# A change to a kernel

A Trainium2 kernel in Tile. Each change is traced through the code before it is run; then its result is given, and at the end why.

## The inputs

From the reference program:

~~~python
D_MODEL = 2048
BATCH = 1
SEQ = 512
DEPTH = 1
MIX_WIDTH = D_MODEL
ATTN_HEADS = 8
HEAD_DIM = 128
ATTN_WIDTH = ATTN_HEADS * HEAD_DIM
LRU_HEADS = 8
LRU_WIDTH = MIX_WIDTH - ATTN_WIDTH
LRU_BLOCK = LRU_WIDTH // LRU_HEADS
CONV_WIDTH = 4
LRU_C = 8.0
D_FF = 4 * D_MODEL
Q_BLOCK = 128
N_MOD = 6
IN_COLS = 3 * ATTN_WIDTH + 2 * LRU_WIDTH
EPS = 1e-6
kernel_name = "hymba_stickbreak_rglru_sqrelu_adaln"
_drawn_inputs = setup_inputs
def setup_inputs(seed: int = 0) -> dict:
    key = jax.random.key(seed)
    ks = jax.random.split(key, 24)
    f32 = jnp.float32
    nrm = lambda k, shape, s: jax.random.normal(k, shape, f32) * s
    u = jax.random.uniform(ks[11], (DEPTH, LRU_WIDTH), f32, 0.9, 0.999)
    a_base = u ** (1.0 / LRU_C)
    lru_lambda = jnp.log(a_base) - jnp.log1p(-a_base)
    return {
        "x": nrm(ks[0], (BATCH, SEQ, D_MODEL), 1.0),
        "c": nrm(ks[1], (BATCH, D_MODEL), 1.0),
        "w_ada": nrm(ks[2], (DEPTH, D_MODEL, N_MOD * D_MODEL), 0.5 * D_MODEL ** -0.5),
        "b_ada": nrm(ks[3], (DEPTH, N_MOD * D_MODEL), 0.02),
        "g_norm_mix": 1.0 + nrm(ks[4], (DEPTH, D_MODEL), 0.02),
        "w_in": nrm(ks[5], (DEPTH, D_MODEL, IN_COLS), D_MODEL ** -0.5),
        "w_conv": nrm(ks[6], (DEPTH, CONV_WIDTH, LRU_WIDTH), CONV_WIDTH ** -0.5),
        "b_conv": nrm(ks[7], (DEPTH, LRU_WIDTH), 0.02),
        "w_rg_a": nrm(ks[8], (DEPTH, LRU_HEADS, LRU_BLOCK, LRU_BLOCK), LRU_BLOCK ** -0.5),
        "b_rg_a": nrm(ks[9], (DEPTH, LRU_WIDTH), 0.02),
        "w_rg_x": nrm(ks[10], (DEPTH, LRU_HEADS, LRU_BLOCK, LRU_BLOCK), LRU_BLOCK ** -0.5),
        "b_rg_x": nrm(ks[12], (DEPTH, LRU_WIDTH), 0.02),
        "lru_lambda": lru_lambda,
        "g_attn_out": 1.0 + nrm(ks[13], (DEPTH, ATTN_WIDTH), 0.02),
        "g_lru_out": 1.0 + nrm(ks[14], (DEPTH, LRU_WIDTH), 0.02),
        "w_out": nrm(ks[15], (DEPTH, MIX_WIDTH, D_MODEL), MIX_WIDTH ** -0.5),
        "g_norm_mlp": 1.0 + nrm(ks[16], (DEPTH, D_MODEL), 0.02),
        "w_mlp_in": nrm(ks[17], (DEPTH, D_MODEL, D_FF), D_MODEL ** -0.5),
        "w_mlp_out": nrm(ks[18], (DEPTH, D_FF, D_MODEL), D_FF ** -0.5),
        "g_norm_final": 1.0 + nrm(ks[19], (D_MODEL,), 0.02),
    }
def setup_inputs(seed=0):
    import zlib
    import numpy as np
    out = dict(_drawn_inputs(seed))
    spreads = {}
    factors = {'g_norm_mix': 8.0,
     'b_conv': 4.353,
     'b_rg_a': 37.388,
     'b_rg_x': 30.725,
     'g_attn_out': 105.027,
     'g_lru_out': 111.875,
     'g_norm_mlp': 17.925,
     'g_norm_final': 24.5}
    for name, (base, spread) in spreads.items():
        noise = np.random.default_rng([zlib.crc32(name.encode()), seed]).standard_normal(out[name].shape)
        drawn = base * np.exp(spread * noise) if base else spread * noise
        out[name] = __import__('jax').numpy.asarray(drawn.astype(out[name].dtype))
    for name, factor in factors.items():
        out[name] = (out[name] * factor).astype(out[name].dtype)
    return out
~~~

## The kernel

This version passes the check below. Parts that the changes do not touch are left out, as marked.

~~~python
import itertools
import math
from contextlib import ExitStack
import concourse.bass as bass
import concourse.tile as tile
from concourse import bass_isa
from concourse import mybir
from concourse._compat import with_exitstack
F32 = mybir.dt.float32
F32R = mybir.dt.float32r
AF = mybir.ActivationFunctionType
ALU = mybir.AluOpType
PSUM = bass.MemoryType.PSUM
P = 128
S = 512
D = 2048
NK = D // P
HEADS = 8
AW = 1024
DFF = 8192
EPS = 1e-6
QSCALE = 128.0 ** -0.5
C_BADA = 0
C_GMIX = 96
C_GMLP = 112
C_GFIN = 128
C_GATT = 144
C_GLRU = 152
C_CONV = 160
C_BCONV = 192
C_BRA = 200
C_BRX = 208
C_LAM = 216
NPK = 224
SH1, SC1, GT1, SH2, SC2, GT2 = range(6)
URGENT = 150
EVAC = 88
BUFS = {"cb": 2, "a": 64, "ga": 4, "n": 5}
COLS = {
# ... lines 40 to 42 left out
STAGES = {
# ... lines 44 to 48 left out
BANKS = ["mm"] * 4 + ["z"] * 3 + ["o"]
BANKS2 = ["o"] + ["z"] * 3 + ["mm"] * 4
PBUFS = {"mm": 4, "z": 3, "o": 1}
# ... lines 52 to 65 left out
):
    nc = tc.nc
    sp = ctx.enter_context(tc.tile_pool(name="sp", bufs=1))
    region = {side: ctx.enter_context(ExitStack()) for side in ("right", "left")}
    pools, split_tag = {}, itertools.cycle(["w4"] * 4 + ["w5"])
    def stage(name):
        side, tags = STAGES[name]
        for tag in [t for t, (_, _, s) in pools.items() if s == side]:
            del pools[tag]
        region[side].close()
        pool = region[side].enter_context(tc.tile_pool(name=name, bufs=1, reuse_waits="tile", side=side))
        for tag, bufs in tags.items():
            pools[tag] = pool, bufs, side
            new(tag)
    pp = ctx.enter_context(tc.tile_pool(name="pp", bufs=1, space=PSUM))
    dp = ctx.enter_context(tc.tile_pool(name="dp", bufs=1, space=bass.MemoryType.DRAM))
    count = [0]
    def T(tag, dt=F32, cols=None):
        return new(next(split_tag) if tag == "w4" else tag, dt, cols)
    def new(tag, dt=F32, cols=None):
        count[0] += 1
        pool, bufs = (sp, BUFS[tag]) if tag in BUFS else pools[tag][:2]
        return pool.tile([P, cols or COLS[tag]], dt, tag=tag, name=f"{tag}_{count[0]}", bufs=bufs)
    def bank(tag):
        count[0] += 1
        return pp.tile([P, S], F32, tag=tag, name=f"ps_{tag}_{count[0]}", bufs=PBUFS[tag])
    def const(cols, name, dt=F32):
        return sp.tile([P, cols], dt, tag=name, name=name)
# ... lines 94 to 96 left out
    mm = nc.tensor.matmul
    def f32(ap):
        return ap.bitcast(F32)
    def low(out, full, high):
        tt(out=out, in0=full, in1=f32(high), op=ALU.subtract)
    def split(full, tag):
        h = T(tag, F32R)
        act(h, full, AF.Copy)
        lo = T(tag, F32R)
        low(lo, full, h)
        return h, lo
# ... lines 108 to 116 left out
    def col(base, j):
        return vec[:, base + j : base + j + 1]
# ... lines 119 to 142 left out
    def later(ins):
        return tc.keep_in_program_order(ins)
    def mod(m, j):
        return mods[:, m * NK + j : m * NK + j + 1]
    class Rows:
        def __init__(self, *ms):
            self.todo = [(m * NK + j, q) for m in ms for j in range(NK) for q in range(2)]
            self.tiles = {}
        def load(self, n, tags):
            queue = nc.sync if tags is MID else nc.sync if tags is LATE else nc.sync
            for _ in range(n):
                if self.todo and tags:
                    i, q = self.todo.pop(0)
                    t = T(next(tags))[:, :1024]
                    later(queue.dma_start(t, w_adaT[i * P : (i + 1) * P, q * 1024 : (q + 1) * 1024]))
                    self.tiles[i, q] = t
# ... lines 159 to 179 left out
    MID = itertools.cycle(["x"])
    LATE = itertools.cycle(["x", "tt"])
# ... lines 182 to 199 left out
        def __init__(self, ap, tok):
            self.ap, self.tok = ap, tok
        def __getitem__(self, at):
            assert at[1] == self.tok
            return self.ap
    def mm3(out, wh, wl, ah, al, start, stop, pin=False, **kw):
        first = mm(out, wh, ah, start=start, stop=False, **kw)
        if pin:
            later(first)
        mm(out, wh, al, start=False, stop=False, **kw)
        mm(out, wl, ah, start=False, stop=stop, **kw)
    def blk(o):
        return slice(o * P, (o + 1) * P)
    class Lane:
        def __init__(self):
            self.queue, self.wait = [], 0.0
        def add(self, *gens):
            self.queue += gens
        def next(self):
            if not self.queue:
                return False
            try:
                self.wait += next(self.queue[0]) or 0.0
            except StopIteration:
                self.queue.pop(0)
            return True
        def run(self, dt):
            self.wait -= dt
            while self.wait <= 1e-6 and self.next():
                pass
            if not self.queue:
                self.wait = max(self.wait, 0.0)
        def drain(self):
            while self.next():
                pass
            self.wait = 0.0
    bg, bgl, bg2 = Lane(), Lane(), Lane()
    def tick(dt=1.0):
        for lane in (bg, bgl, bg2):
            lane.run(dt)
    def ending(load, step, ks, done, dt=0.5):
        w = [load(k) for k in ks]
        for o in range(4):
            for k, w_ in zip(ks, w):
                step(k, w_, [o])
            done(o)
            tick(dt)
    def group(banks, ks, src, operand, done, begun=(0, None)):
        def step(k, w, os=range(4)):
            for o in os:
                mm3(banks[o], w[0][:, blk(o)], w[1][:, blk(o)], *operand(k), k == ks[0], k == ks[-1])
        for i, k in enumerate(ks[:-2]):
            if i == begun[0] and begun[1]:
                begun[1]()
            step(k, weights(src(k)))
            tick()
        ending(lambda k: weights(src(k)), step, ks[-2:], done)
    def rnorm(*args):
        return list(rnorm_steps(*args))[1]
# ... lines 259 to 281 left out
    def add_square(acc, src, tmp, first):
        if first:
            act(acc, src, AF.Square)
        else:
            act(tmp, src, AF.Square)
            tt(out=acc, in0=acc, in1=tmp, op=ALU.add)
    XR, XG = 3 * AW, 4 * AW
    acc = T("n")
    xs, xhl, hT = {}, {}, {}
    def load_x(k):
        xs[k] = T("a")
        with tc.high_priority(offset=XPRI):
            ins = nc.sync.dma_start(xs[k], xT[blk(k), :])
            if k == 0:
                later(ins)
        add_square(acc, xs[k], T("n"), k == 0)
    def prep1(k, tags):
        rows.row(SC1, k, tags)
        g = gm1[:, k : k + 1]
        stt(out=g, in0=mod(SC1, k), scalar=1.0, in1=col(C_GMIX, k), op0=ALU.add, op1=ALU.mult)
        h, lo = T("a", F32R), T("a", F32R)
        act(h, xs[k], AF.Copy, scale=g)
        stt(out=lo, in0=xs[k], scalar=g, in1=f32(h), op0=ALU.mult, op1=ALU.subtract)
        xhl[k] = h, lo
    def prep2(k):
        rows.row(SH1, k, EARLY)
        t = xs[k]
        stt(out=t, in0=t, scalar=gm1[:, k : k + 1], in1=r1, op0=ALU.mult, op1=ALU.mult)
        h, lo = T("a", F32R), T("a", F32R)
        act(h, t, AF.Identity, bias=mod(SH1, k))
        stt(out=lo, in0=t, scalar=mod(SH1, k), in1=f32(h), op0=ALU.add, op1=ALU.subtract)
        hT[k] = (h, lo)
    def copy(i, out, src):
        if i % 2:
            act(out, src, AF.Copy)
        else:
            nc.vector.tensor_copy(out, src)
    AHEAD, XPRI = 3, 42
    def weights1(k, halves=(0, 1)):
        return [weights(w_in[blk(k), XR + i * 512 : XR + (i + 1) * 512], tag="a", urgent=min(k * 28, URGENT), pin=True) for i in halves]
    RPRI = 250
    EARLY = itertools.cycle(["x", "tt"] * 3 + ["x"])
# ... lines 324 to 363 left out
    def src_v(k, h0, n):
        return w_in[blk(k), 2 * AW + h0 * P : 2 * AW + (h0 + n) * P]
    def qk_evac(bs, h0, os=range(4)):
        for b in os:
            h, lo = T("a", F32R), T("a", F32R)
            s = QSCALE if b < 2 else 1.0
            with tc.high_priority(offset=EVAC):
                act(h, bs[b], AF.Copy, scale=s)
                stt(out=lo, in0=bs[b], scalar=s, in1=f32(h), op0=ALU.mult, op1=ALU.subtract)
            qk[(b // 2, h0 + b % 2)] = (h, lo)
    def v_mm(bs, w, k, os=range(4)):
        ah, al = hT[k]
        for o, b in ((o, b) for o in os for b in (o % 2 * 2, o % 2 * 2 + 1)):
            wh, wl = (t[:, o // 2 * 256 : o // 2 * 256 + 256] for t in w)
            out = bs[o][:, (b % 2) * 256 : (b % 2) * 256 + 256]
            st = k == 0 and b % 2 == 0
            mm(out, ah[:, blk(b)], wh, start=st, stop=False, skip_group_check=True)
            mm(out, al[:, blk(b)], wh, start=False, stop=False, skip_group_check=True)
            mm(out, ah[:, blk(b)], wl, start=False, stop=k == NK - 1, skip_group_check=True)
    def v_evac(bs, h0, os=range(4)):
        for o in os:
            p, b = o // 2, o % 2
            h, lo = T("a", F32R), T("a", F32R)
            with tc.high_priority(offset=EVAC):
                act(h, bs[o], AF.Copy)
                tt(out=lo, in0=bs[o], in1=f32(h), op=ALU.subtract)
            for j in range(2):
                for hd in range(2):
                    c = slice(j * 256 + hd * P, j * 256 + (hd + 1) * P)
                    vt[(h0 + 2 * p + hd, 2 * b + j)] = (h[:, c], lo[:, c])
# ... lines 394 to 403 left out
    def qk_group(h0, begun=(0, None)):
        bs = [bank("mm") for _ in range(4)]
        group(bs, range(NK), lambda k: src_qk[blk(k), :, h0 * P : (h0 + 2) * P], lambda k: hT[k], lambda o: qk_evac(bs, h0, [o]), begun)
    def v_group(h0):
        bs = [bank("mm") for _ in range(4)]
        load, step = lambda k: weights(src_v(k, h0, 4)), lambda k, w, os: v_mm(bs, w, k, os)
        for k in range(NK - 2):
            step(k, load(k), range(4))
            tick()
        ending(load, step, range(NK - 2, NK), lambda o: v_evac(bs, h0, [o]))
# ... lines 414 to 492 left out
    def lru_out(o0):
        for o in range(o0, o0 + 4):
            act(xg_t[o], xg_t[o], AF.Gelu_apprx_tanh)
        yield 1.0
        for o in range(o0, o0 + 4):
            g = xg_t[o]
            tt(out=g, in0=conv_y[o], in1=g, op=ALU.mult)
            add_square(acc_l, g, T("n"), o == 0)
            yield 1.0
    acc_a = T("n")
    AT = {0: (0, 0), 1: (1, 0), 3: (1, 384), 2: (2, 0)}
    TB = [(0, 512), (512, 512), (1024, 256)]
    def cols(j, t0):
        b, off = AT[j]
        return slice(off + t0 - P * j, off + S - P * j)
    def tcols(j, t0):
        b, off = AT[j]
        return slice(TB[b][0] + off + t0 - P * j, TB[b][0] + off + S - P * j)
# ... lines 511 to 552 left out
    def values(hd, w, wh, wl):
        ob = bank("o")
        for j in range(4):
            vh, vl = vt[(hd, j)]
            c = tcols(j, P * j)
            mm3(ob[:, P * j :], vh, vl, wh[:, c], wl[:, c], j == 0, j == 3, pin=j == 0)
        o = T("a")
        act(o, ob, AF.Copy)
        add_square(acc_a, o, w[:, :S], hd == 0)
        o_t.append(o)
    D1, D2, D3 = 5.0, 1.0, 2.66
    def pair(h0):
        a = scores(h0)
        yield D1
        a = shares(*a)
        yield D2
        b = scores(h0 + 1)
        yield D3
        values(h0, *a)
        yield D1 - D3
        b = shares(*b)
        yield D2 + D3
        values(h0 + 1, *b)
        yield 0.0
    ready = set()
    def adas(m):
        for j in range(NK):
            if tags2[0] is MID:
                rows2.row(m, j, MID)
                yield pace[0]
            else:
                for q in range(2):
                    rows2.row(m, j, LATE, q)
                    yield pace[0] / 2
        ready.add(m)
    pace = [3.2]
    def ensure(m):
        while m not in ready:
            assert bg2.next()
    mixed = {}
    def mix(k, src, gcol, r):
        stt(out=src, in0=src, scalar=gcol, in1=r, op0=ALU.mult, op1=ALU.mult)
        mixed[k] = split(src, "a")
    def attn_mix():
        r_a = rnorm([acc_a], AW, None)
        yield 2.0
        for o in range(HEADS):
            mix(o, o_t[o], col(C_GATT, o), r_a)
            yield 1.6
    def lru_mix():
        r_l = rnorm([acc_l], AW, None)
        yield 0.93
        for o in range(HEADS):
            mix(HEADS + o, xg_t[o], col(C_GLRU, o), r_l)
            yield 0.42
    def xg_group(o0, tags):
        bs = [bank(t) for t in tags]
        def evac(b):
            t = T("a")
            copy(b, t, bs[b])
            xg_t[o0 + b] = t
        group(bs, range(NK), lambda k: w_in[blk(k), XG + o0 * P : XG + (o0 + 4) * P], lambda k: hT[k], evac)
    bgl.add(lru_shift(), *[conv(o) for o in range(4)])
    bg.add(pair(0))
    qk_group(2)
    bg.drain()
    bg.add(pair(2))
    bg2.add(adas(GT1), adas(SC2), adas(SH2))
    v_group(4)
    bg.drain()
    pace[0] = 1.6
    def recurrence():
        pace[0] = 3.2
        bgl.add(*[gates(o) for o in range(4)], scans(range(4)), *[conv(o) for o in range(4, 8)])
    qk_group(4, (8, recurrence))
    bg.add(pair(4))
    qk_group(6, (8, lambda: bgl.add(*[gates(o) for o in range(4, 8)], scans(range(4, 8)))))
    bg.drain()
    bg.add(pair(6))
    xg_group(0, BANKS[:4])
    bg.drain()
    bgl.drain()
    bg.add(attn_mix())
    bgl.add(lru_out(0))
    tags2[0] = LATE
    rows2.load(5, LATE)
    xg_group(4, BANKS[4:])
    bg.drain()
    bgl.add(lru_out(4))
    bgl.add(lru_mix())
    x1 = {}
    acc1 = T("n")
    ALL = slice(0, S)
    def product(bs, src, operand, ks, tok, first=None, last=None, held=None, keep=None, each=None, part=None, urgent=URGENT):
        first = ks[0] if first is None else first
        last = ks[-1] if last is None else last
        w = {}
        def chunk(bs, k, os=range(4)):
            (wh, wl), (ah, al) = w[k], operand(k)
            for o in os:
                mm3(
                    bs[o][:, tok], wh[:, blk(o)], wl[:, blk(o)], ah[:, tok], al[:, tok], k == first, k == last,
                    skip_group_check=True,
                )
        for k in ks:
            if held is not None and k in held:
                wh, wl = held[k]
            else:
                wh, wl = weights(src(k), keep and keep.get(k), urgent)
                if keep and k in keep:
                    held[k] = (wh, wl)
            w[k] = wh, wl
            if each is None:
                chunk(bs, k)
                tick()
        if each is not None:
            for o in range(len(bs)):
                for i, k in enumerate(ks):
                    part(o, i)
                    chunk(bs, k, [o])
                    tick(0.25)
                each(o)
    def out_src(g):
        return lambda k: w_out[blk(k), g * 512 : (g + 1) * 512]
    def out_evac(outs, g, tok, held=None):
        for o in range(4):
            k = g * 4 + o
            if k not in x1:
                x1[k] = T("a")
            if held:
                xr_ = held[o // 2][:, o % 2 * S : (o % 2 + 1) * S]
            else:
                xr_ = T("n")
                nc.sync.dma_start(xr_[:, tok], xT[blk(k), tok])
            t = x1[k][:, tok]
            stt(out=t, in0=outs[o], scalar=mod(GT1, k), in1=xr_[:, tok], op0=ALU.mult, op1=ALU.add)
            add_square(acc1[:, tok], t, xr_[:, tok], k == 0)
    A_, L_ = list(range(HEADS)), list(range(HEADS, NK))
    mx = lambda k: mixed[k]
    b0, b1 = [bank(t) for t in BANKS[:4]], [bank(t) for t in BANKS[4:]]
    pace[0] = 2.2
    product(b0, out_src(0), mx, A_, ALL, 0, NK - 1)
    product(b1, out_src(1), mx, A_, ALL, 0, NK - 1)
    bgl.drain()
    pace[0] = 2.2
    product(b0, out_src(0), mx, L_, ALL, 0, NK - 1)
    ensure(GT1)
    out_evac(b0, 0, ALL)
    product(b1, out_src(1), mx, L_, ALL, 0, NK - 1)
    out_evac(b1, 1, ALL)
    b0 = [bank(t) for t in BANKS[:4]]
    product(b0, out_src(2), mx, A_, ALL, last=NK - 1)
    ensure(SC2)
    ensure(SH2)
    stage("sums")
    product(b0, out_src(2), mx, L_, ALL, first=0)
    out_evac(b0, 2, ALL)
    stage("mlp")
    stt(
        out=gm2, in0=mods[:, SC2 * NK : (SC2 + 1) * NK], scalar=1.0, in1=vec[:, C_GMLP : C_GMLP + NK],
        op0=ALU.add, op1=ALU.mult,
    )
    KP = NK // 2
    NG = DFF // 512
    HT = 256
    A, B = slice(0, HT), slice(HT, S)
    q_ = lambda i: slice(i * HT, (i + 1) * HT)
    raw_h, raw_l, fin, fin2, half2, other, sums_ = {}, {}, {}, {}, {}, {}, {}
    partD = [dp.tile([P, 6 * S], F32, name=f"part_{g}") for g in range(NG)]
    sumD = [dp.tile([P, 4 * S], F32, name=f"sum_{g}") for g in range(NG)]
    LAST = NG - 4, NG - 3
    p21D = [dp.tile([P, 2 * S], F32, name=f"p21_{g}") if g in LAST else None for g in range(NG)]
    x1D = [dp.tile([P, S], F32, name=f"x1_{k}") for k in range(NK)]
    def prep_a(r2):
        for k in PAIRED:
            j, c = k % KP, k // KP
            if c == 0:
                fin[j], raw_h[j], raw_l[j] = T("a"), T("a", F32R), T("a", F32R)
            t = T("n")[:, :HT]
            stt(out=t, in0=x1[k][:, A], scalar=gm2[:, k : k + 1], in1=r2[:, A], op0=ALU.mult, op1=ALU.mult)
            h = raw_h[j][:, q_(c)]
            act(h, t, AF.Identity, bias=mod(SH2, k))
            act(fin[j][:, q_(c)], t, AF.Identity, bias=mod(SH2, k))
            stt(out=raw_l[j][:, q_(c)], in0=t, scalar=mod(SH2, k), in1=f32(h), op0=ALU.add, op1=ALU.subtract)
            yield 0.7
    def prep_b(r2):
        for k in BACK:
            j, c = k % KP, k // KP
            if c == 0:
                fin2[j] = T("a")
            t = T("n")[:, :HT]
            stt(out=t, in0=x1[k][:, B], scalar=gm2[:, k : k + 1], in1=r2[:, B], op0=ALU.mult, op1=ALU.mult)
            hl = T("a", F32R)
            act(hl[:, q_(0)], t, AF.Identity, bias=mod(SH2, k))
            act(fin2[j][:, q_(c)], t, AF.Identity, bias=mod(SH2, k))
            stt(out=hl[:, q_(1)], in0=t, scalar=mod(SH2, k), in1=f32(hl[:, q_(0)]), op0=ALU.add, op1=ALU.subtract)
            (half2 if c else other)[j] = hl
            yield 0.8
    def sums():
        for j in range(KP)[::-1]:
            f1, f2 = fin[j], fin2[j]
            s12, s34 = T("n"), T("n")
            tt(out=s12[:, q_(0)], in0=f2[:, q_(0)], in1=f2[:, q_(1)], op=ALU.subtract)
            tt(out=s34[:, q_(0)], in0=f1[:, q_(0)], in1=f2[:, q_(0)], op=ALU.subtract)
            tt(out=s12[:, q_(1)], in0=s12[:, q_(0)], in1=f1[:, q_(0)], op=ALU.subtract)
            tt(out=s34[:, q_(1)], in0=f1[:, q_(1)], in1=s12[:, q_(1)], op=ALU.add)
            sums_[j] = [split(t, "a") for t in (s12, s34)]
            yield 2.0
    def norm3(tok, prep, ptag):
        yield 5.0
        rnorm([acc1], D, ptag, tok, r2)
        yield 0.5
        yield from prep(r2)
    def in_src(f0):
        return lambda k: w_mlp_in[blk(k), f0 : f0 + 512]
    def keep_parts(g, r11, r12, r22, r21, dt=1.0):
        for n, r in enumerate((r11, r12, r22, r21)):
            if g:
                act(r, r, AF.Relu)
            act(r, r, AF.Square)
            if n < 3 or p21D[g]:
                for i, t in enumerate(split(r, "a")):
                    dst = (
                        partD[g].rearrange("p (b f i t) -> p b f i t", b=2, f=3, i=2)[:, :, n, i, :] if n < 3
                        else p21D[g].rearrange("p (b i t) -> p b i t", b=2, i=2)[:, :, i, :]
                    )
                    nc.gpsimd.dma_start(dst, f32(t).rearrange("p (b t) -> p b t", b=2))
            yield dt
        dst = sumD[g].rearrange("p (b n t) -> p b n t", b=2, n=4)
        s1, s2 = T("a"), T("a")
        for n, (out, i0, i1, op) in enumerate((
            (s1, r21, r22, ALU.subtract), (s2, s1, r11, ALU.subtract), (r11, r11, r21, ALU.subtract),
            (r12, r12, s2, ALU.add),
        )):
            tt(out=out, in0=i0, in1=i1, op=op)
            nc.gpsimd.dma_start(dst[:, :, n, :], out.rearrange("p (b t) -> p b t", b=2))
            yield dt
    def hold_parts(g, r11, r12, r22, r21):
        out = {}
        for n, r in (("11", r11), ("12", r12), ("22", r22), ("21", r21)):
            act(r, r, AF.Relu)
            act(r, r, AF.Square)
            if n != "21":
                out[n] = split(r, "a")
            yield 0.8
        s1, s2 = T("a"), T("a")
        for n, o, i0, i1, op in (
            ("s1", s1, r21, r22, ALU.subtract), ("s2", s2, s1, r11, ALU.subtract), ("s3", r11, r11, r21, ALU.subtract),
            ("s4", r12, r12, s2, ALU.add),
        ):
            tt(out=o, in0=i0, in1=i1, op=op)
            if n == "s1":
                out[n] = split(s1, "a")
                yield 0.8
            elif n == "s4":
                for n, o in (("s2", s2), ("s3", r11), ("s4", r12)):
                    out[n] = split(o, "a")
                    yield 0.8
        for b in range(2):
            pairs[2 * g + b] = {n: tuple(t[:, q_(b)] for t in ts) for n, ts in out.items()}
    def relu_half(bs):
        rs = T("a"), T("a")
        for r, b in zip(rs, bs):
            act(r, b, AF.Relu)
        return rs
    PAIRED = [k for j in range(KP) for k in (j, j + KP)]
    BACK = [k for j in range(KP)[::-1] for k in (j, j + KP)]
    def halves(bs):
        return [b[:, q_(i)] for b in bs for i in range(2)]
    def half_product(bs, src, operand, ks, held, keep={}):
        for k in ks:
            wh, wl = held[k] if k in held else weights(src(k), keep.get(k, "w4"))
            if k in keep:
                held[k] = wh, wl
            ah, al = operand(k)
            for o, out in enumerate(halves(bs)):
                mm3(
                    out, wh[:, blk(o)], wl[:, blk(o)], ah, al, k == ks[0] and o % 2 == 0, k == ks[-1],
                    skip_group_check=True,
                )
            tick()
    def mixed_half(tok):
        return lambda k: [t[:, tok] for t in mixed[k]]
    def h2_half(tok):
        def of(k):
            j, c = k % KP, k // KP
            if tok.start == 0:
                return raw_h[j][:, q_(c)], raw_l[j][:, q_(c)]
            side = half2 if c else other
            while j not in side:
                assert bg.next()
            return side[j][:, q_(0)], side[j][:, q_(1)]
        return of
    r2 = T("n")
    order = A_ + L_
    x3 = [T("ts") for _ in range(2)]
    for i, t in enumerate(x3):
        nc.sync.dma_start(
            t.rearrange("p (b t) -> p b t", b=2),
            xT[(12 + 2 * i) * P : (14 + 2 * i) * P, :].rearrange("(b p) t -> p b t", p=P),
        )
    b2 = [bank("z") for _ in range(2)]
    held = {}
    half_product(b2, out_src(3), mixed_half(A), order, held, dict(zip(order[8:], ["w3"] * 3 + ["w4"] * 5)))
    out_evac(halves(b2), 3, A, x3)
    b2 = [bank("mm") for _ in range(2)]
    for k in range(12):
        nc.gpsimd.dma_start(x1D[k], x1[k])
    bg.add(norm3(A, prep_a, "o"))
    half_product(b2, out_src(3), mixed_half(B), order[::-1], held)
    bg.drain()
    with tc.high_priority(offset=URGENT):
        out_evac(halves(b2), 3, B, x3)
    for k in range(12, NK):
        nc.gpsimd.dma_start(x1D[k], x1[k])
    b2 = [bank("z"), bank("mm")]
    bg.add(norm3(B, prep_b, "z"), sums())
    held = {}
    half_product(b2, in_src(0), h2_half(A), PAIRED, held, dict(zip(PAIRED[6:], ["w3"] * 3 + ["ts"] * 2 + ["w4"] * 5)))
    r11, r12 = relu_half(b2)
    b2 = [bank("o"), bank("mm")]
    half_product(b2, in_src(0), h2_half(B), BACK, held)
    r21, r22 = relu_half(b2)
    bg.add(keep_parts(0, r11, r12, r22, r21, 0.7))
    SETW, SETE = 200, 330
    def operands(src):
        with tc.high_priority(offset=SETW):
            r = T("raw")
            nc.sync.dma_start(r.rearrange("p (c f) -> p c f", c=2), src)
            t = T("ts")
            tt(
                out=t[:, : 2 * HT].rearrange("p (a b) -> p a b", a=2),
                in0=r[:, HT : 3 * HT].rearrange("p (a b) -> p a b", a=2),
                in1=r[:, q_(0)].unsqueeze(1).broadcast_to([P, 2, HT]), op=ALU.add,
            )
            h, lo = T("w3", F32R), T("w3", F32R)
            act(h, r[:, HT:], AF.Copy)
            tt(out=t[:, q_(2)], in0=t[:, q_(0)], in1=r[:, q_(2)], op=ALU.add)
            tt(out=t[:, q_(3)], in0=t[:, q_(2)], in1=r[:, q_(3)], op=ALU.add)
            low(lo, r[:, HT:], h)
            out = {n: (h[:, q_(i)], lo[:, q_(i)]) for i, n in enumerate(("11", "22", "21"))}
            h, lo = T("w4", F32R), T("w4", F32R)
            act(h, t, AF.Copy)
            low(lo, t, h)
            for i, n in enumerate(("t1", "t3", "t2", "t4")):
                out[n] = h[:, q_(i)], lo[:, q_(i)]
        return out
    PRODUCTS = [("11", "11"), ("s2", "t2"), ("12", "21"), ("s3", "t3"), ("s1", "t1"), ("s4", "22"), ("22", "t4")]
    turn = itertools.cycle(["z"] * 3 + ["mm"] * 4 + ["o"])
    loaded = [None]
    def strassen(src, acts, after=None, pre=None, before=None, js=range(8)):
        bs = [bank(next(turn)) for _ in PRODUCTS]
        if pre:
            n, ts = pre
            with tc.high_priority(offset=SETE):
                for b, t in zip(bs, ts):
                    act(b, t, AF.Copy)
                for b, t in zip(bs[5:], load_pre(n, (5, 6), nc.scalar)):
                    act(b, t, AF.Copy)
        if before:
            loaded[0] = before()
        for j in js:
            w, a = operands(src(j)), acts(j)
            for b, (an, wn) in zip(bs, PRODUCTS):
                (ah, al), (wh, wl) = a[an], w[wn]
                for i in range(2):
                    out, st = b[:, q_(i)], j == js[0] and i == 0 and not pre
                    kw = dict(skip_group_check=True)
                    mm(out, wh[:, blk(i)], ah, start=st, stop=False, **kw)
                    mm(out, wh[:, blk(i)], al, start=False, stop=False, **kw)
                    mm(out, wl[:, blk(i)], ah, start=False, stop=j == js[-1], **kw)
            if after:
                after(j)
            tick()
        return bs
    def combine(bs, c, u, u2, u3):
        p1, p6, p2, p7, p5, p3, p4 = bs
        act(c, p1, AF.Copy)
        tt(out=u2, in0=p6, in1=c, op=ALU.add)
        tt(out=c, in0=p2, in1=c, op=ALU.add)
        tt(out=u3, in0=p7, in1=u2, op=ALU.add)
        tt(out=u, in0=p5, in1=u3, op=ALU.subtract)
        tt(out=u2, in0=p5, in1=u2, op=ALU.subtract)
        tt(out=u2, in0=p3, in1=u2, op=ALU.add)
        tt(out=u3, in0=p4, in1=u3, op=ALU.add)
        return c, u2, u, u3
    def acts_in(j):
        while j not in sums_:
            assert bg.next()
        rh, rl, (s12, s34) = raw_h[j], raw_l[j], sums_[j]
        return {
            "11": (rh[:, q_(0)], rl[:, q_(0)]), "12": (rh[:, q_(1)], rl[:, q_(1)]),
            "22": (half2[j][:, q_(0)], half2[j][:, q_(1)]),
            "s1": (s12[0][:, q_(0)], s12[1][:, q_(0)]), "s2": (s12[0][:, q_(1)], s12[1][:, q_(1)]),
            "s3": (s34[0][:, q_(0)], s34[1][:, q_(0)]), "s4": (s34[0][:, q_(1)], s34[1][:, q_(1)]),
        }
    pairs, loaded_s = {}, {}
    def load_pair(p):
        g, b = p // 2, p % 2
        ts = [T("a", F32R) for _ in range(3)]
        for f, t in enumerate(ts):
            nc.sync.dma_start(f32(t), partD[g][:, (b * 3 + f) * S : (b * 3 + f + 1) * S])
        ss = [T("a", F32R) for _ in range(2)]
        for i, t in enumerate(ss):
            nc.sync.dma_start(f32(t), sumD[g][:, (b * 2 + i) * S : (b * 2 + i + 1) * S])
        loaded_s[p] = ss
        pairs[p] = {n: (t[:, q_(0)], t[:, q_(1)]) for n, t in zip(("11", "12", "22"), ts)}
    def split_pair(p):
        for i, t in enumerate(loaded_s.pop(p)):
            h = T("a", F32R)
            act(h, f32(t), AF.Copy)
            low(t, f32(t), h)
            for n in range(2):
                pairs[p][f"s{2 * i + n + 1}"] = h[:, q_(n)], t[:, q_(n)]
    def acts_out(q):
        p = ORDER[q]
        while p not in pairs:
            assert bg.next()
        return pairs[p]
    NO, NP = 4, DFF // 256
    parts = [
        (0, range(8)), (1, range(8)), (2, range(8)), (3, range(16)), (2, range(8, 16)), (1, range(8, 16)), (0, range(8, 24)),
        (1, range(16, 24)), (2, range(16, 24)), (3, range(16, 28)), (0, range(24, NP)), (1, range(24, NP)), (2, range(24, NP)),
    ]
    final = range(28, NP)
    ORDER = [28, 29, 0, 1, 2, 3, 30, 31] + list(range(4, 28))
    sets = [p for _, ps in parts for p in ps]
    todo = {}
    for q, p in enumerate(ORDER):
        if p < NP - 4:
            use = sets.index(q)
            todo.setdefault(use - 7 - q % 8 + q % 8 * 3 // 2, []).append((load_pair, p))
            todo.setdefault(use - 2, []).append((split_pair, p))
    at = itertools.count(-8)
    def after_set():
        for f, p in todo.get(next(at), []):
            f(p)
    LEAD, row = 3, ["n"]
    def ada_late(m):
        def load(i):
            t = T(row[0])
            tc.keep_in_program_order(nc.sync.dma_start(t, w_adaT[(m * NK + i // 4) * P : (m * NK + i // 4 + 1) * P, i % 4 * S : (i % 4 + 1) * S]))
            return t
        ts = [load(i) for i in range(LEAD)]
        for i in range(4 * NK):
            t, q = ts.pop(0), i % 4
            if i + LEAD < 4 * NK:
                ts.append(load(i + LEAD))
            yield pace[0]
            if q == 0:
                ga = T("ga")
            stt(
                out=t, in0=t, scalar=1.0, in1=cb[q // 2][:, q % 2 * S : (q % 2 + 1) * S], op0=ALU.mult, op1=ALU.mult,
                accum_out=ga[:, q : q + 1],
            )
            if q == 3:
                tt(out=ga[:, :2], in0=ga[:, :2], in1=ga[:, 2:4], op=ALU.add)
                stt(
                    out=mod(m, i // 4), in0=ga[:, 0:1], scalar=ga[:, 1:2], in1=col(C_BADA, m * NK + i // 4),
                    op0=ALU.add, op1=ALU.add,
                )
        ready.add(m)
    pace[0] = 2.6
    w_pair = w_mlp_in.rearrange("(c k p) f -> k p c f", c=2, p=P)
    for g in range(1, NG):
        if g == 2:
            bg2.add(ada_late(GT2))
        last = (lambda j: after_set()) if g == NG - 1 else None
        bs = strassen(lambda j: w_pair[j][:, :, g * 512 : (g + 1) * 512], acts_in, last, js=range(KP)[:: -1 if g == 1 else 1])
        with tc.high_priority(offset=SETE):
            r = [T("a") for _ in range(4)]
            q11, q12, q22, q21 = combine(bs, *r)
            rs = q12, q11, q21, q22
        bg.add((keep_parts if g < NG - 2 else hold_parts)(g, *rs))
    row[0] = "a"
    prodD = [[dp.tile([P, S], F32, name=f"prod_{n}_{i}") for i in range(7)] for n in range(NO)]
    w_blocks = w_mlp_out.rearrange("(g c b p) d -> g b p c d", c=2, b=2, p=P)
    x2 = {}
    acc2 = None
    def load_pre(n, js, queue=nc.gpsimd):
        ts = [T("n") for _ in js]
        for t, j in zip(ts, js):
            queue.dma_start(t, prodD[n][j])
        return ts
    def quarters(n, q11, q12, q22, q21):
        for i in range(2):
            for q, o, tok in ((q11, 2, A), (q12, 0, A), (q22, 0, B), (q21, 2, B)):
                yield n * 4 + o + i, tok, q[:, q_(i)]
    yD = [dp.tile([P, S], F32, name=f"y_{i}") for i in range(4)]
    p21 = {}
    nxt = None
    for i, (n, ps) in enumerate(parts):
        seen = {m for m, _ in parts[: i + 1]}
        left = [m for m, _ in parts[i + 1 :]]
        def before():
            if left and left[0] in seen:
                return left[0], load_pre(left[0], range(5))
        def after(p):
            after_set()
        src = lambda q: w_blocks[ORDER[q] // 2][ORDER[q] % 2][:, :, n * 512 : (n + 1) * 512]
        bs = strassen(src, acts_out, after, nxt, before, ps)
        nxt = loaded[0]
        if n not in left and n < NO - 1:
            ensure(GT2)
            if acc2 is None:
                acc2 = T("a")
            cs = [T("cb"), T("cb")]
            qs = [t[:, j * S : (j + 1) * S] for t in cs for j in range(2)]
            for k in range(n * 4, n * 4 + 4):
                x2[k] = T("a")
                nc.sync.dma_start(x2[k], x1D[k])
            with tc.high_priority(offset=SETE):
                qs = combine(bs, *qs)
            with tc.high_priority(offset=SETW):
                for k, tok, q in quarters(n, *qs):
                    t = x2[k][:, tok]
                    stt(out=t, in0=q, scalar=mod(GT2, k), in1=t, op0=ALU.mult, op1=ALU.add)
                for k in range(n * 4, n * 4 + 4):
                    add_square(acc2, x2[k], T("a"), k == 0)
        elif n not in left:
            with tc.high_priority(offset=SETE):
                qs = combine(bs, *[T("a") for _ in range(4)])
            for q, d in zip(qs, yD):
                nc.gpsimd.dma_start(d, q)
        else:
            with tc.high_priority(offset=SETE):
                for j, b in enumerate(bs):
                    t = T("a")
# ... lines 1081 to 1083 left out
    NF = DFF // P
# ... lines 1085 to 1099 left out
    def hid_half(tok):
        def of(f):
            p, c = f // 4 * 2 + f % 2, f // 2 % 2
            h, lo = pairs[p][("11", "12")[c]] if tok.start == 0 else pairs[p]["22"] if c else p21[p]
            return Half(h, tok), Half(lo, tok)
        return of
    def outp_src(g):
        return lambda k: w_mlp_out[blk(k), g * 512 : (g + 1) * 512]
    def mlp_evac(bs, k0, tok, os=None):
        for o in range(len(bs)) if os is None else os:
            k = k0 + o
            t = x2[k][:, tok]
            stt(out=t, in0=bs[o][:, tok], scalar=mod(GT2, k), in1=t, op0=ALU.mult, op1=ALU.add)
    rp = {}
    def square(tok, k):
        q = T("ts" if k < 14 else "cb")
        act(q[:, tok], x2[k][:, tok], AF.Square)
        sq[k] = q
    def sums(tok, k):
        if k == 11:
            rp[tok.start] = bank("z")
        mm(rp[tok.start][:, tok], ones, sq[k][:, tok], start=k == 11, stop=k == NK - 1)
    sq = {11: acc2}
    def norm4(tok):
        rnorm(None, D, rp[tok.start], tok, rf)
        yield 1.0
        for k in range(NK):
            t = x2[k][:, tok]
            stt(out=t, in0=t, scalar=col(C_GFIN, k), in1=rf[:, tok], op0=ALU.mult, op1=ALU.mult)
            (nc.scalar if k % 2 else nc.sync).dma_start(outT[blk(k), tok], t)
            yield 0.7
    held = {}
# ... lines 1132 to 1136 left out
    def part(o, i):
        if o == 0 and i == 3:
            for k in range(11, NK):
                sums(A, k)
            bg.add(norm4(A))
        if o > 0 and i == 3:
            sums(B, 10 + o)
    def each(o):
        mlp_evac(b4, 12, B, [o])
        square(B, 12 + o)
# ... lines 1147 to 1152 left out
TABLES = [
# ... lines 1154 to 1165 left out
    at, done, before = 0, {}, -1
# ... lines 1167 to 1171 left out
        before = uses[at - 1][0]
# ... lines 1173 to 1186 left out
        if b is not block and any(i.name in names for i in b.instructions):
# ... lines 1188 to 1206 left out
def kernel(**inputs):
# ... lines 1208 to 1214 left out
    for name, a in _layout(inputs).items():
        a = _np.ascontiguousarray(a)
        arrays[f"in_{name}_dram"] = a
        args.append(nc.dram_tensor(f"in_{name}_dram", a.shape, _mybir.dt.from_np(a.dtype), kind="ExternalInput").ap())
    args.append(nc.dram_tensor("out_0_dram", (D, S), F32, kind="ExternalOutput").ap())
# ... lines 1220 to 1225 left out
~~~

## The check

Each version is built for the chip and then run in the instruction-level simulator with its race detector on. The run must end, and the outputs must be finite and agree with the reference within bounds. A version can fail by a data race, a semaphore race, a deadlock, NaN or inf, wrong values, a read of memory that it has not written, or a refusal by the build. The simulator fills memory that was never written with NaN and refuses most reads of bytes that still belong to an earlier tile. Tile gives a tile its slot at its first write; tiles of one tag take their slots in the order in which the code first writes them, while other ready work may be reordered; a deadlock over slots is found when the kernel is built.

## Change 1, to the kernel above

~~~diff
--- before.py
+++ after.py
@@ -757,7 +757,7 @@
             tt(out=s12[:, q_(1)], in0=s12[:, q_(0)], in1=f1[:, q_(0)], op=ALU.subtract)
             tt(out=s34[:, q_(1)], in0=f1[:, q_(1)], in1=s12[:, q_(1)], op=ALU.add)
             sums_[j] = [split(t, "a") for t in (s12, s34)]
-            yield 2.0
+            yield 2.5
     def norm3(tok, prep, ptag):
         yield 5.0
         rnorm([acc1], D, ptag, tok, r2)
~~~

### Trace

1. The diff has one hunk. In `sums()` (the `bg` generator), `yield 2.0` becomes `yield 2.5`. It alters no shape, bank, operand or semaphore directly. It changes where later `bg` steps are written in the program, and so the order of first writes for tag `"a"` (64 slots).

2. Pacing rule. `Lane.run` does `self.wait -= dt`, then steps while `self.wait <= 1e-6`. With wait 0 at the start, a step runs at the first tick T not less than the sum of earlier yields. `bg.drain()` set wait to 0, and no tick falls before the first `half_product(b2, in_src(0), h2_half(A), ...)`. T counts from there: ticks 1-16 are the A product, 17-32 the B product, 33-40 strassen g=1 (8 trips), and 41 onward g=2.

3. The steps of `norm3(B, prep_b, "z")`. Yields are 5.0, then 0.5, then 16 of 0.8, which sums to 18.3. The prep steps fall due at 5.5 through 17.5. `h2_half(B)` needs j=7 at tick 16 and j=0 near tick 30, so nothing is forced. `sums()` starts at 18.3 in both versions.

4. The steps of `sums()`. Before, they are due at 18.3 + 2.0n, with the last at 32.3 and the end at 34.3. After, they are due at 18.3 + 2.5n: 18.3, 20.8, ..., 30.8, 33.3, 35.8, with the end at 38.3. Does g=1 read `sums_[j]` too early? Its `js` run from 7 down to 0, the order in which `sums` writes. Trip 6 (after tick 38) needs the entry due at 33.3, and trip 7 needs the one due at 35.8. Even a late entry would be forced by `while j not in sums_: assert bg.next()`. This closes.

5. The steps of `keep_parts(0, ..., 0.7)`, queued after tick 32. It has 8 steps: m=0..3 square, m=0..2 also split, and m=4..7 combine. Before, m=7 is due at 34.3 + 4.9 = 39.2, so all of it is written by tick 40, before g=1's results are evacuated. After, at tick 39 `sums` ends, m=0 runs (39.0) and m=1 runs (39.7). At tick 40 m=2 runs (40.4). Steps m=3..7 are left for g=2.

6. Then g=1 ends and `r = [T("a") for _ in range(4)]` is written by `combine` while `keep_parts(0)` is unfinished. Does tag `"a"` still have room? The live tiles are:
 - `raw_h` and `raw_l`: 8 + 8 = 16, read by `acts_in` through g=15.
 - `half2`: 8, likewise. `other` is done after the B product.
 - `sums_`: `[split(t, "a") for t in (s12, s34)]` gives 4 tiles per j, so 32.
 - That makes 56 persistent tiles. `x1`, `fin`, `fin2` and `mixed` are released by then.
 - Group 0's `r11, r12, r22, r21`: 4, still read by m=3..7.
 - Group 1's four combine outputs: 4, read by `keep_parts(1)`, which stands behind `keep_parts(0)` in the lane.
 The total is 64. The split tiles of m=0..2 drain by their gpsimd DMAs and do not count.

7. Next, tick 41 runs m=3. Its `if n < 3 or p21D[g]` is false for g=0, so it takes no tile. Tick 42 runs m=4: `s1, s2 = T("a"), T("a")`, with `tt(out=s1, in0=r21, in1=r22)`. `s1` would be tile 65. Could any of the 64 be freed first? Group 0's `r21` and `r11` are read by `s1`, `s2` and the later `r11`/`r12` steps. Group 1's tiles are last read in `keep_parts(1)`, whose splits are `"a"` tiles first written after `s1`. The 56 are read by strassen groups up to 15, beyond g=2. Each release depends on work behind `s1`.

8. Could reordering rescue it, with `s1` written before the combine outputs? First writes of one tag keep code order, and `high_priority(offset=SETE)` only pulls combine earlier. So no.

9. Check of the count against the passing code. Before, s1 and s2 of group 0 come with 56 + 4 + 2 = 62 live, and group 1's four come after group 0's are released. For g≥1, dt=1.0 gives steps 0 and 1 on the first tick and one on each of the next six, so step 7 runs at tick 7 of 8. Each keep therefore ends before the next four tiles. With a split pair in flight beside six tiles the total is 64, which still fits, so the count agrees.

10. Other places. `"n"` in `sums` takes two tiles per step, both consumed by the splits of the same step. Later dependencies and addresses follow the emitted program, so no race appears. `weights` and `rnorm_steps` are partly left out, but neither can free any of the 64 tiles.

11. Weighing. One fault was found: `s1` of group 0 wants a 65th `"a"` slot while every holder is released only by later work. It arises on every schedule that keeps tag order, and the build would find it as a cycle over slots. No earlier fault was seen. The forecast is a deadlock.

Verdict before the run: it deadlocks (chance of passing: 5 in 100).

### Result

The version deadlocked.

~~~text
DeadlockException: Deadlock detected!
Tile a_1679_8572 (needed by I-8574, InstTensorTensor from kernel.py::787) is waiting for a slot of tag 'a' of pool 'sp' (bufs=64); all of that tag's slots are held by a_1391_6943, a_1392_6944, a_1396_6968, a_1397_6969, a_1403_7010, a_1404_7011, a_1410_7040, a_1411_7041, a_1419_7087, a_1420_7088, a_1426_7117, a_1427_7118, a_1433_7147, a_1434_7148, a_1442_7194, a_1443_7195, a_1469_7362, a_1477_7393, a_1487_7441, a_1496_7488, a_1503_7518, a_1512_7565, a_1519_7595, a_1520_7599, a_1521_7600, a_1528_7638, a_1531_7660, a_1532_7662, a_1533_7664, a_1534_7666, a_1537_7698, a_1538_7700, a_1539_7702, a_15 [cut]
Tile ps_o_1734_8971 (needed by I-8997, InstMatmult from kernel.py::921) is waiting for a slot of tag 'o' of pool 'pp' (bufs=1); all of that tag's slots are held by ps_o_1656_8444.
Tile ps_z_1735_8972 (needed by I-9003, InstMatmult from kernel.py::921) is waiting for a slot of tag 'z' of pool 'pp' (bufs=3); all of that tag's slots are held by ps_z_1657_8445, ps_z_1658_8446, ps_z_1659_8447.
Tile ps_mm_1738_8975 (needed by I-9021, InstMatmult from kernel.py::921) is waiting for a slot of tag 'mm' of pool 'pp' (bufs=4); all of that tag's slots are held by ps_mm_1660_8448, ps_mm_1661_8449, ps_mm_1662_8450, ps_mm_1733_8970.
Tile w3_1761_9160 (needed by I-9162, InstActivation from kernel.py::889) is waiting for a slot of tag 'w3' of pool 'mlp' (bufs=6); all of that tag's slots are held by w3_1742_8981, w3_1743_8982, w3_1748_9039, w3_1749_9040, w3_1754_9097, w3_1755_9098.
Tile w4_1757_9104 (needed by I-9106, InstTensorTensor from kernel.py::101) is waiting for a slot of tag 'w4' of pool 'sums' (bufs=4); all of that tag's slots are held by w4_1744_8987, w4_1745_8988, w4_1750_9045, w4_1751_9046.
Tile ts_1768_9222 (needed by I-9223, InstTensorTensor from kernel.py::883) is waiting for a slot of tag 'ts' of pool 'sums' (bufs=2); all of that tag's slots are held by ts_1753_9095, ts_1760_9158.
[cut]
~~~

## Trying a fix

Steps 5 to 7 found it: a_1679_8572, wanted by I-8574 at line 787, is group 0's s1 facing 64 held slots of "a" (list cut). One repair is to write the rest of keep_parts(0) before combine's tiles; draining bg there keeps yield 2.5 and serves every group.

~~~diff
--- before.py
+++ after.py
@@ -1020,4 +1020,5 @@
         last = (lambda j: after_set()) if g == NG - 1 else None
         bs = strassen(lambda j: w_pair[j][:, :, g * 512 : (g + 1) * 512], acts_in, last, js=range(KP)[:: -1 if g == 1 else 1])
+        bg.drain()
         with tc.high_priority(offset=SETE):
             r = [T("a") for _ in range(4)]
~~~

The drain writes m=3 to m=7 of group 0 after tick 40, so s1 and s2 come at 56 + 4 + 2 = 62 tiles, and group 1's four follow once group 0's are released. The drain leaves the lane empty with wait 0, as in the passing kernel, and later drains find nothing to write. The remaining risk is an effect of the slower sums on slots of "a" or "n" that the first message hid; it looks small. Chance of passing: 91 in 100.

The patched version passed the check.

The run confirms that writing the rest of `keep_parts(0)` before combine's tiles removes the deadlock; the patched version was not run on a chip. The patch cures the fault and keeps `yield 2.5`. It gives up the pacing of m=3 to m=7, now written together after g=1 instead of spread over g=2's ticks. The calls for later groups, which by the count have nothing left to write, were not tested alone.

## Why change 1 failed

The rule that decides the case comes from the check's text: tiles of one tag are first written in the order in which the code writes them. Before the change, `sums()` ended at 34.3, so the last step of `keep_parts(0, ...)` fell due at 39.2, inside g=1. That placed all of group 0's `"a"` tiles ahead of g=1's `r = [T("a") for _ in range(4)]`.

On a chip. The build stops while the instructions are being ordered, so no program exists and nothing reaches a chip.

The trace in hindsight. Steps 5 to 7 decided it, and the run of the patched version bears them out. One slip: step 5 writes "m=0 runs (39.0) and m=1 runs (39.7)" and "m=2 runs (40.4)"; those steps are due at 38.3, 39.0 and 39.7, the printed figures being the next due times. The ticks it gives, 39, 39 and 40, stand. The tile numbers support tick 42: after the g=2 banks, ending at `ps_mm_1662`, two sets of six operand tiles and four of `ada_late` lead to 1679. Step 8's claim that priority cannot reverse the order is borne out by the deadlock. `weights` and `rnorm_steps` were left out, but nothing rested on them.

To carry over. When a pacing yield changes in a lane whose generators run one behind another, recompute when the next generator takes its tiles, and count the slots of the shared tag at the point where the main program first writes its own tiles.
